# First-layer RMS factors computed from the transposed input instead of a second, token-major load of x

A Trainium2 kernel in Tile, reviewed for correctness before it was run.

## The reference

~~~python
import math
import jax, jax.numpy as jnp
from jax import lax
import numpy as np
D_MODEL = 1024
BATCH = 1
SEQ = 512
DEPTH = 2
HEAD_DIM = 64
N_HEADS_DSWA = 8
DSWA_GROUPS = ((128, 1), (512, 4), (2048, 16))
N_HEADS_DIFF = 4
DIFF_VDIM = 2 * HEAD_DIM
WIDTH_DSWA = N_HEADS_DSWA * HEAD_DIM
WIDTH_DIFF = N_HEADS_DIFF * DIFF_VDIM
MIX_WIDTH = WIDTH_DSWA + WIDTH_DIFF
IN_SPLITS = (WIDTH_DSWA,) * 4 + (WIDTH_DIFF,) * 4
IN_COLS = sum(IN_SPLITS)
ROPE_THETA = 500000.0
ROPE_DIM = HEAD_DIM // 4
PLE_DIM = 256
Q_BLOCK = 128
RMS_EPS = 1e-6
SUBLN_EPS = 1e-5
kernel_name = "hymba_dswa_diffattn_ple"
def rmsnorm(x, g, eps=RMS_EPS):
    xf = x.astype(jnp.float32)
    y = xf * lax.rsqrt(jnp.mean(xf * xf, axis=-1, keepdims=True) + eps)
    return (y * g.astype(jnp.float32)).astype(x.dtype)
def rope_partial(x, pos):
    half = ROPE_DIM // 2
    inv = jnp.power(ROPE_THETA, -jnp.arange(half, dtype=jnp.float32) * (2.0 / ROPE_DIM))
    ang = pos.astype(jnp.float32)[:, None] * inv[None, :]
    cos, sin = jnp.cos(ang), jnp.sin(ang)
    xr = x[..., :ROPE_DIM].astype(jnp.float32)
    x1, x2 = xr[..., :half], xr[..., half:]
    rot = jnp.concatenate([x1 * cos - x2 * sin, x2 * cos + x1 * sin], axis=-1).astype(x.dtype)
    return jnp.concatenate([rot, x[..., ROPE_DIM:]], axis=-1)
def dilated_window_group(q, k, v, window, dilation):
    b, h, s, dh = q.shape
    w = window // dilation
    unit = w * dilation
    sp = -(-s // unit) * unit
    L = sp // dilation
    nb = L // w
    def to_blocks(t):
        t = jnp.pad(t, ((0, 0), (0, 0), (0, sp - s), (0, 0)))
        t = t.reshape(b, h, L, dilation, dh).swapaxes(2, 3)
        return t.reshape(b, h, dilation, nb, w, dh)
    def with_prev(t):
        prev = jnp.pad(t[:, :, :, :-1], ((0, 0), (0, 0), (0, 0), (1, 0), (0, 0), (0, 0)))
        return jnp.concatenate([prev, t], axis=4)
    qb = to_blocks(q)
    kc = with_prev(to_blocks(k))
    vc = with_prev(to_blocks(v))
    sc = jnp.einsum('bhrnqd,bhrnkd->bhrnqk', qb, kc).astype(jnp.float32) * (dh ** -0.5)
    i = jnp.arange(w)[:, None]
    j = jnp.arange(2 * w)[None, :]
    dist = w + i - j
    band = (dist >= 0) & (dist <= w)
    mask = band[None] & ((jnp.arange(nb)[:, None, None] > 0) | (j >= w)[None])
    sc = jnp.where(mask, sc, -jnp.inf)
    m = jnp.max(sc, axis=-1, keepdims=True)
    e = jnp.exp(sc - m)
    den = jnp.sum(e, axis=-1)
    o = jnp.einsum('bhrnqk,bhrnkd->bhrnqd', e, vc.astype(jnp.float32)) / den[..., None]
    lse = m[..., 0] + jnp.log(den)
    def from_blocks(t):
        rest = t.shape[5:]
        t = t.reshape((b, h, dilation, L) + rest).swapaxes(2, 3)
        return t.reshape((b, h, sp) + rest)[:, :, :s]
    return from_blocks(o), from_blocks(lse)
def dilated_attention(q, k, v):
    outs, lses = [], []
    for window, dilation in DSWA_GROUPS:
        o, lse = dilated_window_group(q, k, v, window, dilation)
        outs.append(o)
        lses.append(lse)
    wts = jax.nn.softmax(jnp.stack(lses, axis=0), axis=0)
    return jnp.sum(wts[..., None] * jnp.stack(outs, axis=0), axis=0).astype(q.dtype)
def diff_attention(q, k, v, lam, lambda_init, subln_gain):
    b, h, _, s, dh = q.shape
    nq = s // Q_BLOCK
    qb = q.reshape(b, h, 2, nq, Q_BLOCK, dh).transpose(3, 0, 1, 2, 4, 5)
    kpos = jnp.arange(s)
    def block(args):
        qblk, idx = args
        qpos = idx * Q_BLOCK + jnp.arange(Q_BLOCK)
        sc = jnp.einsum('bhcqd,bhckd->bhcqk', qblk, k).astype(jnp.float32) * (dh ** -0.5)
        causal = kpos[None, :] <= qpos[:, None]
        pr = jax.nn.softmax(jnp.where(causal, sc, -jnp.inf), axis=-1)
        a = pr[:, :, 0] - lam * pr[:, :, 1]
        return jnp.einsum('bhqk,bhkd->bhqd', a.astype(v.dtype), v)
    o = lax.map(block, (qb, jnp.arange(nq)))
    o = o.transpose(1, 2, 0, 3, 4).reshape(b, h, s, DIFF_VDIM)
    return rmsnorm(o, subln_gain, SUBLN_EPS) * (1.0 - lambda_init)
def hybrid_layer(h, p_i, layer_idx, norm_gain, w_in, w_out, lq1, lk1, lq2, lk2,
                 subln_gain, ple_norm_gain, w_ple_gate, w_ple):
    b, s, _ = h.shape
    pos = jnp.arange(s)
    u = rmsnorm(h, norm_gain) @ w_in
    qa, ka, va, ga, qd, kd, vd, gd = jnp.split(u, list(np.cumsum(IN_SPLITS)[:-1]), axis=-1)
    def heads_a(t):
        return t.reshape(b, s, N_HEADS_DSWA, HEAD_DIM).transpose(0, 2, 1, 3)
    qa_h = rope_partial(heads_a(qa), pos)
    ka_h = rope_partial(heads_a(ka), pos)
    oa = dilated_attention(qa_h, ka_h, heads_a(va))
    oa = oa.transpose(0, 2, 1, 3).reshape(b, s, WIDTH_DSWA)
    def heads_b(t):
        return t.reshape(b, s, N_HEADS_DIFF, 2, HEAD_DIM).transpose(0, 2, 3, 1, 4)
    qd_h = rope_partial(heads_b(qd), pos)
    kd_h = rope_partial(heads_b(kd), pos)
    vd_h = vd.reshape(b, s, N_HEADS_DIFF, DIFF_VDIM).transpose(0, 2, 1, 3)
    lambda_init = 0.8 - 0.6 * math.exp(-0.3 * layer_idx)
    lam = (jnp.exp(jnp.sum(lq1.astype(jnp.float32) * lk1.astype(jnp.float32)))
           - jnp.exp(jnp.sum(lq2.astype(jnp.float32) * lk2.astype(jnp.float32)))
           + lambda_init)
    od = diff_attention(qd_h, kd_h, vd_h, lam, lambda_init, subln_gain)
    od = od.transpose(0, 2, 1, 3).reshape(b, s, WIDTH_DIFF)
    y = jnp.concatenate([oa * jax.nn.silu(ga), od * jax.nn.silu(gd)], axis=-1) @ w_out
    h = h + y
    gate = jax.nn.sigmoid(rmsnorm(h, ple_norm_gain) @ w_ple_gate)
    return h + (p_i @ w_ple) * gate
def setup_inputs(seed: int = 0) -> dict:
    key = jax.random.key(seed)
    ks = jax.random.split(key, 16)
    f32 = jnp.float32
    nrm = lambda k, shape, scale: jax.random.normal(k, shape, f32) * scale
    return {
        "x": nrm(ks[0], (BATCH, SEQ, D_MODEL), 1.0),
        "p": nrm(ks[1], (DEPTH, BATCH, SEQ, PLE_DIM), 1.0),
        "attn_norm_gain": 1.0 + nrm(ks[2], (DEPTH, D_MODEL), 0.02),
        "w_in": nrm(ks[3], (DEPTH, D_MODEL, IN_COLS), D_MODEL ** -0.5),
        "w_out": nrm(ks[4], (DEPTH, MIX_WIDTH, D_MODEL), MIX_WIDTH ** -0.5),
        "lambda_q1": nrm(ks[5], (DEPTH, HEAD_DIM), 0.1),
        "lambda_k1": nrm(ks[6], (DEPTH, HEAD_DIM), 0.1),
        "lambda_q2": nrm(ks[7], (DEPTH, HEAD_DIM), 0.1),
        "lambda_k2": nrm(ks[8], (DEPTH, HEAD_DIM), 0.1),
        "subln_gain": 1.0 + nrm(ks[9], (DEPTH, DIFF_VDIM), 0.02),
        "ple_norm_gain": 1.0 + nrm(ks[10], (DEPTH, D_MODEL), 0.02),
        "w_ple_gate": nrm(ks[11], (DEPTH, D_MODEL, D_MODEL), D_MODEL ** -0.5),
        "w_ple": nrm(ks[12], (DEPTH, PLE_DIM, D_MODEL), 0.5 * PLE_DIM ** -0.5),
        "final_norm_gain": 1.0 + nrm(ks[13], (D_MODEL,), 0.02),
    }
def reference(x, p, attn_norm_gain, w_in, w_out, lambda_q1, lambda_k1, lambda_q2,
              lambda_k2, subln_gain, ple_norm_gain, w_ple_gate, w_ple, final_norm_gain):
    h = x
    for i in range(DEPTH):
        h = hybrid_layer(h, p[i], i, attn_norm_gain[i], w_in[i], w_out[i],
                         lambda_q1[i], lambda_k1[i], lambda_q2[i], lambda_k2[i],
                         subln_gain[i], ple_norm_gain[i], w_ple_gate[i], w_ple[i])
    return rmsnorm(h, final_norm_gain)
_drawn_inputs = setup_inputs
def setup_inputs(seed=0):
    import zlib
    import numpy as np
    out = dict(_drawn_inputs(seed))
    spreads = {}
    factors = {'attn_norm_gain': 3.275,
     'subln_gain': 6.817,
     'ple_norm_gain': 8.0,
     'final_norm_gain': 2.745}
    for name, (base, spread) in spreads.items():
        noise = np.random.default_rng([zlib.crc32(name.encode()), seed]).standard_normal(out[name].shape)
        drawn = base * np.exp(spread * noise) if base else spread * noise
        out[name] = __import__('jax').numpy.asarray(drawn.astype(out[name].dtype))
    for name, factor in factors.items():
        out[name] = (out[name] * factor).astype(out[name].dtype)
    return out
~~~

## The kernel before

This version passed the check below.

Parts that the change does not touch are left out, as marked.

~~~python
import bisect
import math
import numpy as np
import concourse.bass as bass
from concourse import mybir
from concourse.masks import make_identity
F32 = mybir.dt.float32
F32R = mybir.dt.float32r
AF = mybir.ActivationFunctionType
OP = mybir.AluOpType
PSUM = bass.MemoryType.PSUM
DRAM = bass.MemoryType.DRAM
D = 1024
S = 512
DEPTH = 2
HD = 64
PLE = 256
T = S // 128
KB = D // 128
ROPE_THETA = 500000.0
ROPE_DIM = 16
NEG = -1.0e30
EPS = 1e-6
SUB_EPS = 1e-5
QOFF = [0, 128, 384, 768]
UNITS = 48
def const_tables():
# ... lines 28 to 41 left out
    dist = 384 + r - k
    mult = (((dist >= 0) & (dist <= 128)).astype(np.int64) + ((dist >= 0) & (dist % 4 == 0))
            + ((dist >= 0) & (dist % 16 == 0)))
    ma = np.where(mult > 0, 8.0 * np.log(np.maximum(mult, 1)), NEG).astype(np.float32)
    md = np.where(dist >= 0, 0.0, NEG).astype(np.float32)
    return np.ascontiguousarray(np.stack([c, s, ma, md], axis=1))
# ... lines 48 to 67 left out
class Machine:
    def __init__(self, nc):
        self.log, self.call = [], 0
        self.eng = {"PE": nc.tensor, "ACT": nc.scalar, "DVE": nc.vector, "POOL": nc.gpsimd, "SP": nc.sync}
    def proxy(self, e):
        return Proxy(self, e)
    @staticmethod
    def region(ap):
# ... lines 76 to 89 left out
        runs = [off]
        for st, n in free[:-1]:
            if st:
                runs = [r + st * i for r in runs for i in range(n)]
        n = free[-1][1] if free[-1][0] else 1
        m = 0
        for r in runs:
            m |= ((1 << n) - 1) << r
        return (p0 // 32, (p0 + np_ + 31) // 32), m
    def add(self, e, op, args, kw):
        outs = [args[0]] + ([kw["accum_out"]] if kw.get("accum_out") is not None else [])
        ins = [a for a in list(args[1:]) + [v for k, v in kw.items() if k != "accum_out"]
               if hasattr(a, "ap") and hasattr(a, "offset")]
        self.log.append((e, op, args, kw, outs, ins, self.call))
    @staticmethod
    def cost(e, op, args, kw):
# ... lines 106 to 109 left out
        aps = [a for a in args[1:] if hasattr(a, "ap")]
        acc = kw.get("accum_out") is not None
        if e == "PE":
            if op == "transpose":
# ... lines 114 to 117 left out
        if e == "ACT":
            by_row = any(hasattr(kw.get(k), "ap") for k in ("scale", "bias"))
            t = 0.18 + 0.00084 * n + (0.19 if acc else 0.0) + (0.1 if by_row else 0.0)
        elif e == "DVE":
            two = sum(a.space != PSUM and a.free_size() == n for a in aps) >= 2
# ... lines 123 to 128 left out
            else:
                t = 0.15 + 0.00106 * n + (0.08 if acc else 0.0)
        else:
            t = 0.6 if n <= 1 else 1.0 if n <= 8 else 0.1 + 0.0026 * n
        return t, t + 0.08
    def accesses(self, x):
        e, op, args, kw, outs, ins, call = x
        todo = []
        for aps, w in ((ins, False), (outs, True)):
            for a in aps:
                if a.space == DRAM and not a.name.startswith("hsave"):
# ... lines 140 to 150 left out
        if e == "PE":
            todo.append(((outs[0].name, "sums"), 1, True))
        return todo
    def schedule(self):
# ... lines 155 to 164 left out
        N = len(nodes)
# ... lines 166 to 173 left out
        for i, n in enumerate(nodes):
            dep = set()
            for j in n:
                todo = self.accesses(log[j])
                for k, m, w in todo:
                    for p, mp, wp in seen.get(k, ()):
                        if (w or wp) and mp & m:
                            dep.add(p)
                for k, m, w in todo:
                    lst = seen.setdefault(k, [])
# ... lines 184 to 228 left out
            if isinstance(done[i], tuple):
                t = max([t] + landed[-8:-7])
                free[e] = t + busy[i]
                dma = max(dma, t + 1.4) + done[i][1] / 230e3
                fin = dma + 0.6
                landed.append(fin)
            else:
                fin = t + done[i]
            for s in succ[i]:
                if eng[s] == "PE":
                    r = t + busy[i] if e == "PE" else fin + MARGIN
                else:
                    r = fin
                ready_at[s] = max(ready_at[s], r)
                left[s] -= 1
                if not left[s]:
                    waiting[eng[s]].append(s)
        self.model = (max(free.values()), order, nodes, eng, busy, preds)
        return [j for _, _, i in order for j in nodes[i]]
    def replay(self):
        for i in self.schedule():
            e, op, args, kw = self.log[i][:4]
            getattr(self.eng[e], op)(*args, **kw)
class Proxy:
    def __init__(self, machine, e):
        self.machine, self.e = machine, e
    def __getattr__(self, op):
        def call(*args, **kw):
            self.machine.add(self.e, op, args, kw)
        return call
START = 8.0
MARGIN = 1.5
SEQ = ["vd", "d0", "d1", "va", "a0", "a1", "gd", "ga", "o0", "o1", "p0", "p1"]
QD = [7.6, 8.6, 9.6, 10.6, 11.6, 12.6, 13.6, 14.6]
QA = [19.6, 20.6, 21.6, 22.6, 23.6, 24.6, 25.6, 26.6]
LT, LP, LO = 1.5, 2.15, 1.3
PASSES = ((0, 0), (0, 1), (1, 0))
TO = [0, 512, 896, 1152]
def trunk(tc, x, p, w_in, w_out, w_gate, w_ple, final_gain, tables, xt, gt, lams, sub, out):
    nc = tc.nc
    x2 = x.rearrange("b s d -> (b s) d")
    out2 = out.rearrange("b s d -> (b s) d")
    M = Machine(nc)
    ACT, DVE, POOL, SPQ, PE = (M.proxy(e) for e in ("ACT", "DVE", "POOL", "SP", "PE"))
    mm = PE.matmul
    with tc.tile_pool(name="sb", bufs=1) as sb, tc.tile_pool(name="ps", bufs=1, space=PSUM) as psp, \
            tc.tile_pool(name="dr", bufs=1, space=DRAM) as drp:
        XY = [sb.tile([128, 16 * 512], F32R, name=f"xy{i}") for i in range(2)]
        NPAIR = 5
        RING = sb.tile([128, NPAIR, 2, 2, 512], F32R, name="ring")
        NSTG = 3
        STG = sb.tile([128, NSTG, 2, 512], F32, name="stg")
        QK = sb.tile([128, 2, 6, 512], F32R, name="qk")
        NT = sb.tile([128, 3, 512], F32R, name="nt")
        FR = sb.tile([128, 12 * 512], F32, name="fr")
        PT = sb.tile([128, 2, 1280], F32R, name="pt")
        OF = sb.tile([128, 8, 512], F32, name="of")
        MISC = sb.tile([128, 3, 512], F32, name="misc")
        CT = sb.tile([128, 4, 512], F32, name="ct")
        CR = sb.tile([128, 3, 512], F32, name="cr")
        GT = sb.tile([128, DEPTH * 2 * KB], F32, name="gt")
        IDT = sb.tile([128, 128], F32, name="idt")
        ST = sb.tile([128, 192], F32, name="st")
        hsave = drp.tile([D, S], F32, name="hsave")
        BANK = [psp.tile([128, 512], F32, name=f"b{i}") for i in range(8)]
        C, SN, MA, MD = (CT[:, i, :] for i in range(4))
        NHALF = ST[:, 0:4]
        LAM = [ST[:, 4 + l:5 + l] for l in range(DEPTH)]
        GSUB = [ST[:, 8 + l:9 + l] for l in range(DEPTH)]
        SS = ST[:, 16:32]
        RS = ST[:, 32:36]
        RS0 = ST[:, 136:140]
        VAR = ST[:, 36:40]
        RF = ST[:, 140:144]
        DST = ST[:, 40:56]
        HST = ST[:, 64:128]
        C0, SN0, RB = (CR[:, i, :] for i in range(3))
        FRB = FR.rearrange("p (b n) -> p b n", n=512)
        def HC(kb):
# ... lines 308 to 310 left out
        XN = H
        SQ = [FRB[:, 8 + i, :] for i in range(2)]
        ACC = FRB[:, 10, :]
        PB = [FR[:, 1280 * i:1280 * (i + 1)] for i in range(3)]
        RT = [[FR[:, 3840 + 1024 * i + 512 * j:3840 + 1024 * i + 512 * (j + 1)] for j in range(2)]
# ... lines 316 to 323 left out
        GN = [OF[:, 2 * i:2 * i + 2, :].rearrange("p a n -> p (a n)") for i in range(2)]
        PTF = OF[:, 4:6, :]
        TH = [OF[:, 6 + i, :] for i in range(2)]
        GP = [OF[:, 2 + i, :] for i in range(2)]
        PLT = [PT[:, i, 0:1024].rearrange("p (k n) -> p k n", k=2) for i in range(2)]
# ... lines 329 to 331 left out
        NWARM = 14
# ... lines 333 to 335 left out
        def move(dst, src):
            SPQ.dma_start(dst.bitcast(F32), src.bitcast(F32))
        loads = []
        def add_pair(t, us, src, hi, lo, eng):
# ... lines 340 to 342 left out
        def emit_loads():
            order = sorted(range(len(loads)), key=lambda i: loads[i][:2])
            for n, i in enumerate(order):
                t, us, src, hi, lo, eng = loads[i]
                st = stage(n)
                def load(st=st, src=src):
                    SPQ.dma_start(st, src)
                def high(st=st, hi=hi):
                    ACT.activation(hi, st, AF.Copy)
                def low(k, st=st, hi=hi, lo=lo, eng=eng):
                    eng[k].tensor_sub(lo[:, k], st[:, k], hi[:, k])
                if n <= NSTG:
                    at(-10, 54.05 + 0.1 * n, load)
# ... lines 356 to 362 left out
        def chunk(s0, src, k0=0):
            slots = {}
            for r in range(4):
# ... lines 366 to 369 left out
                if s0 == 0:
                    t, us = -10, 62.0 + 0.05 * r
                    eng = [DVE, POOL]
                else:
                    t, us = (s0 - 1.5, 0.0) if r == 0 else (s0 - 1 + 0.25 * r, 0.1)
                    eng = [POOL, POOL] if r < 3 else [DVE, POOL]
                add_pair(t, us, src[row], RING[:, slot, 0], RING[:, slot, 1], eng)
            def w(lo, kb):
                return RING[:, slots[kb // 2], lo, kb % 2, :]
            return w
        nunit = [0]
        def unit(s, w, ureg, kind, idx, done, k0=0, cols=slice(0, 512), length=1.0):
            o = BANK[nunit[0] % 2][:, cols]
            nunit[0] += 1
            def part(i):
                kb = (i + k0) % KB
                for n, (ul, wl) in enumerate(PASSES):
                    if kind == "tok":
                        a, b = UT(ureg, ul, kb)[:, idx * 128:(idx + 1) * 128], w(wl, kb)[:, cols]
                    else:
                        a, b = w(wl, kb)[:, idx * 128:(idx + 1) * 128], UT(ureg, ul, kb)
                    mm(o, a, b, start=(i == 0 and n == 0), stop=(i == KB - 1 and n == 2))
            for i in range(KB):
                pe(s + length * i / 8, 0.648 * length, part, i)
            done(s + 0.99 * length, o)
        def units_by_rows(s0, w, ureg, dones):
            o = [BANK[0], BANK[1], bank(), bank()]
            def part(r, t):
                for kb in (2 * r, 2 * r + 1):
                    for n, (ul, wl) in enumerate(PASSES):
                        mm(o[t], UT(ureg, ul, kb)[:, t * 128:(t + 1) * 128], w(wl, kb),
                           start=(kb == 0 and n == 0), stop=(kb == KB - 1 and n == 2))
            for r in range(4):
                for t in range(T):
                    pe(s0 + r + 0.25 * t, 1.362, part, r, t)
            for t in range(T):
                dones[t](s0 + 3.2 + 0.25 * t, o[t])
        def split(kb, reg, g):
            gain = GT[:, g * KB + kb:g * KB + kb + 1]
            ACT.activation(UT(reg, 0, kb), HC(kb), AF.Copy, scale=gain)
            DVE.scalar_tensor_tensor(UT(reg, 1, kb), HC(kb), gain, UT(reg, 0, kb), op0=OP.mult, op1=OP.subtract)
        def squares(kb):
            to = SQ[kb % 2] if kb else ACC
            ACT.activation(to, HC(kb), AF.Square)
            if kb:
                POOL.tensor_add(ACC, ACC, to)
        def factors(tt, scale):
            b = {}
            def tr():
                b[0] = bank()
                for t in range(T):
                    PE.transpose(b[0][:, t * 128:(t + 1) * 128], ACC[:, t * 128:(t + 1) * 128], IDT)
            def f():
                DVE.tensor_reduce(VAR, b[0].rearrange("p (t n) -> p t n", n=128), axis=mybir.AxisListType.X, op=OP.add)
                DVE.tensor_scalar(VAR, VAR, scale / D, scale * EPS, op0=OP.mult, op1=OP.add)
                POOL.tensor_tensor(RS, VAR, NHALF, op=OP.pow)
            pe(tt, 0.436, tr)
            at(tt, 0.1, f)
        def spread(tt, rs, rot):
            b = {}
            def tr():
                b[0] = bank()
                for t in range(T):
                    PE.transpose(b[0][:, t * 128:(t + 1) * 128], rs[:, t:t + 1].to_broadcast([128, 128]), IDT)
            def f():
                ACT.activation(RB, b[0], AF.Copy)
                if rot:
                    DVE.tensor_mul(C0, C, b[0])
                    DVE.tensor_mul(SN0, SN, b[0])
            pe(tt, 0.436, tr)
            at(tt, 0.1, f)
        def sumsq(t, h):
            ACT.activation(GP[h], H(t, h), AF.Square, scale=1.0 / 32, accum_out=SS[:, 2 * t + h:2 * t + h + 1])
        def rstd(t, to=RS):
            DVE.tensor_scalar(VAR[:, t:t + 1], SS[:, 2 * t:2 * t + 1], SS[:, 2 * t + 1:2 * t + 2],
                              EPS, op0=OP.add, op1=OP.add)
            POOL.tensor_tensor(to[:, t:t + 1], VAR[:, t:t + 1], NHALF[:, 0:1], op=OP.pow)
        def xn(t, h, gain):
            DVE.scalar_tensor_tensor(XN(t, h), H(t, h), RF[:, t:t + 1],
                                     gain[:, 512 * h:512 * (h + 1)], op0=OP.mult, op1=OP.mult)
        def load_gain(i, src):
            SPQ.dma_start(GN[i], src.partition_broadcast(128))
        def setup():
            DVE.memset(PT[:, 0, 0:512].bitcast(F32), 0.0)
            DVE.memset(NHALF, -0.5)
            for i in range(2):
                for e in range(2):
                    POOL.memset(QK[64 - 64 * e:128 - 64 * e, i, 4 + e].bitcast(F32), 0.0)
            ACT.activation(ST[:, 132:136], NHALF, AF.Exp)
            make_identity(nc, IDT)
        def load_gt():
            SPQ.dma_start(GT, gt)
        def load_xt(r):
            SPQ.dma_start(FRB[:, 2 * r:2 * r + 2, :], xt[:, 2 * r:2 * r + 2, :])
        def xt_hi(kb):
            ACT.activation(UT(0, 0, kb), FRB[:, kb, :], AF.Copy, scale=GT[:, kb:kb + 1])
        def xt_lo(kb):
            DVE.scalar_tensor_tensor(UT(0, 1, kb), FRB[:, kb, :], GT[:, kb:kb + 1], UT(0, 0, kb),
                                     op0=OP.mult, op1=OP.subtract)
        X0 = [FR[:, 4096:5120], FR[:, 5120:6144], GN[0], GN[1]]
        def load_x(t):
            SPQ.dma_start(X0[t], x2[t * 128:(t + 1) * 128, :])
        def x_sumsq(t, h):
            v = X0[t][:, 512 * h:512 * h + 512]
            acc = SS[:, 2 * t + h:2 * t + h + 1]
            if h:
                ACT.activation(v, v, AF.Square, scale=1.0 / 32, accum_out=acc)
            else:
                DVE.tensor_tensor_reduce(v, v, v, scale=1.0 / D, scalar=0.0, op0=OP.mult, op1=OP.add,
                                         accum_out=acc)
        def warm_up():
            b = bank()
            for i in range(NWARM):
                mm(b, PT[:, 0, 0:128], PT[:, 0, 0:512], start=(i == 0), stop=(i == NWARM - 1))
        def load_tables(i):
            SPQ.dma_start(CT[:, 2 * i:2 * i + 2, :], tables[:, 2 * i:2 * i + 2, :])
        LR = MISC[:, 0, :].rearrange("p (l a d) -> p l a d", l=DEPTH, a=4)
        def load_lambdas():
            SPQ.dma_start(MISC[:, 0, :], lams.partition_broadcast(128))
            SPQ.dma_start(ST[:, 8:8 + DEPTH], sub)
        def lambdas():
            tmp = ST[:, 128:132]
            prod = MISC[:, 2, 0:256].rearrange("p (l c d) -> p l c d", l=DEPTH, c=2)
            DVE.tensor_mul(prod, LR[:, :, 0::2, :], LR[:, :, 1::2, :])
            DVE.tensor_reduce(tmp, MISC[:, 2, 0:256].rearrange("p (c d) -> p c d", d=HD),
                              axis=mybir.AxisListType.X, op=OP.add)
            ACT.activation(tmp, tmp, AF.Exp)
            for l in range(DEPTH):
                li = 0.8 - 0.6 * math.exp(-0.3 * l)
                DVE.scalar_tensor_tensor(LAM[l], tmp[:, 2 * l + 1:2 * l + 2], -li,
                                         tmp[:, 2 * l:2 * l + 1], op0=OP.add, op1=OP.subtract)
                DVE.tensor_scalar(GSUB[l], GSUB[l], 0.5 * (1.0 - li), None, op0=OP.mult)
        def st(us, f, *a):
            at(-10, 60 + us, f, *a)
        st(-9, setup)
        st(-8.5, load_gt)
        for r in range(4):
            st(-6 + 0.1 * r, load_xt, r)
        at(0, 0.5, load_tables, 0)
        at(0, 0.6, load_tables, 1)
        at(0, 0.7, load_lambdas)
        at(3.5, 0, lambdas)
        pe(-3, 6.0, warm_up)
        for kb in range(KB):
            st(2.0 + 0.1 * kb, xt_hi, kb)
            st(2.05 + 0.1 * kb, xt_lo, kb)
        for t in range(T):
            st(3.0 + 0.3 * t, load_x, t)
            for h in range(2):
                st(3.1 + 0.3 * t, x_sumsq, t, h)
            st(3.2 + 0.3 * t, rstd, t, RS0)
        spread(2.5, RS0, True)
        nP = [0]
        nst = [0]
        def softmax_rows(b, pr, e, mask):
            r = {}
            buf = QK[:, pr % 2]
            q, k1, k2 = buf[:, e], buf[:, 2 + e], buf[:, 4 + e]
            def qk(i):
                if i == 0:
                    r["P"] = PB[nP[0] % 3]
                    nP[0] += 1
                    s = HST[:, 16 * (nst[0] % 4):16 * (nst[0] % 4) + 16]
                    nst[0] += 1
                    r["m"], r["d"], r["r"] = (s[:, 4 * j:4 * j + 4] for j in range(3))
                if i in (0, 2, 3):
                    r["b"] = bank()
                o = r["b"][:, 128:384] if i == 1 else r["b"][:, 0:(i + 1) * 128]
                r[i] = o
                n = (i + 1) * 128
                mm(o, q[:, i * 128:(i + 1) * 128], k1[:, 0:n], start=True, stop=False)
                mm(o, q[:, i * 128:(i + 1) * 128], k2[:, 0:n], start=False, stop=True)
            def pq(i):
                return r["P"][:, QOFF[i]:QOFF[i] + (i + 1) * 128]
            def mx(i):
                DVE.tensor_tensor_reduce(pq(i), r[i], mask[:, 512 - (i + 1) * 128:], scale=-0.125,
                                         scalar=3.0e38, op0=OP.add, op1=OP.min,
                                         accum_out=r["m"][:, i:i + 1])
            def ex(i):
                ACT.activation(pq(i), pq(i), AF.Exp, bias=r["m"][:, i:i + 1], scale=-1.0,
                               accum_out=r["d"][:, i:i + 1])
            def rec():
                DVE.reciprocal(r["r"], r["d"])
            r["rec"] = rec
            for i in range(4):
                pe(b + (0.0, 0.01, 0.13, 0.26)[i], (0.11, 0.22, 0.33, 0.43)[i], qk, i)
                at(b + (0.01, 0.01, 0.13, 0.26)[i], 0.1 + 0.05 * i, mx, i)
                at(b + 0.26, (0.3, 0.7, 1.2, 1.8)[i], ex, i)
            r["pq"] = pq
            return r
        def transposed(tb, r):
            bk = {}
            W, O = [512, 384, 384], [0, 512, 896]
# ... lines 563 to 577 left out
        def head_a(l, B, pr, e, vreg):
            b = B + QA[2 * pr + e]
            r = softmax_rows(b, pr, e, MA)
            def norm(i):
                ACT.activation(r["pq"](i), r["pq"](i), AF.Copy, scale=r["r"][:, i:i + 1])
            at(b + 0.26, 2.6, r["rec"])
            for i in range(4):
# ... lines 585 to 594 left out
            def ev1():
                ACT.activation(MISC[0:64, e, :], o[0][64:128, :], AF.Copy, scale=0.5)
            def ev2():
                DVE.scalar_tensor_tensor(OF[64 * e:64 * e + 64, pr, :], o[0][0:64, :], 0.5, MISC[0:64, e, :],
                                         op0=OP.mult, op1=OP.add)
            for j in range(4):
                pe(b + LP + 0.05 * j, (0.432, 0.324, 0.216, 0.216)[j], pv, j)
            at(b + LP + 0.15, 0.1, ev1)
            at(b + LP + 0.15, 0.65, ev2)
        def head_d(l, B, pr, vreg):
# ... lines 605 to 607 left out
            def lam():
                r2["rec"]()
                DVE.scalar_tensor_tensor(r2["r"], r1["d"], LAM[l], r2["r"], op0=OP.mult, op1=OP.mult)
                DVE.scalar_tensor_tensor(r1["r"], r1["d"], SUB_EPS, r1["d"], op0=OP.mult, op1=OP.mult)
            def comb(i):
                DVE.scalar_tensor_tensor(r1["pq"](i), r2["pq"](i), r2["r"][:, i:i + 1], r1["pq"](i),
                                         op0=OP.mult, op1=OP.add)
            at(b + 0.26, 2.6, lam)
            for i in range(4):
# ... lines 617 to 638 left out
            def sq(i):
                ACT.activation(jk, ot[:, i, :], AF.Square, accum_out=DST[:, i:i + 1])
            def rs():
                DVE.scalar_tensor_tensor(DST[:, 4:8], DST[:, 0:4], 1.0 / 128, r1["r"], op0=OP.mult, op1=OP.add)
                POOL.tensor_tensor(DST[:, 8:12], DST[:, 4:8], NHALF, op=OP.pow)
            def sc():
                DVE.tensor_mul(ot, ot, DST[:, 8:12].unsqueeze(2).to_broadcast([128, 4, 128]))
# ... lines 646 to 649 left out
            def ev3():
                ACT.activation(OF[:, 4 + pr, :], o[2], AF.Copy, scale=GSUB[l])
            for i in range(4):
                pe(b + LP + 0.07 * i, 0.218 * (i + 1), pv, i)
# ... lines 654 to 663 left out
        SHUF = list(range(8, 16)) + list(range(8)) + list(range(16, 32))
        nrt = [0]
        def qk_done(pr, isk):
            def done(t, o):
# ... lines 668 to 674 left out
                def rot2():
                    POOL.tensor_mul(r[0][1], r[0][1], SN0)
                    POOL.tensor_add(r[0][0], r[0][0], r[0][1])
                def hi():
                    ACT.activation(NT[:, 2 * isk], r[0][0], AF.Copy)
# ... lines 680 to 703 left out
        def v_done(view, nh, rs):
            def done(t, o):
                src = o.rearrange("p (h d) -> p h d", h=nh)
                def hi():
                    ACT.activation(view[:, :, 0, :], src, AF.Copy, scale=rs)
                def lo():
                    DVE.scalar_tensor_tensor(view[:, :, 1, :], src, rs, view[:, :, 0, :],
                                             op0=OP.mult, op1=OP.subtract)
                at(t, 0.05, hi)
                at(t, 0.6, lo)
            return done
        def gate_done(kb, ureg, lo_from):
            def done(t, o):
                sg = MISC[:, 2, :]
                def f():
                    g = RT[1][kb % 2]
                    DVE.tensor_mul(g, o, RB)
                    ACT.activation(sg, g, AF.Tanh, scale=0.5)
                    DVE.scalar_tensor_tensor(sg, sg, 1.0, g, op0=OP.add, op1=OP.mult)
                def g():
                    DVE.tensor_mul(OF[:, kb, :], OF[:, kb, :], sg)
# ... lines 725 to 733 left out
        def wout_done(kb, reg, g):
            def done(s, o):
                def add():
                    DVE.tensor_add(HC(kb), HC(kb), o)
                at(s, 0.05, add)
                at(s, 0.7, split, kb, reg, g)
                at(s, 1.3, squares, kb)
            return done
        def ple_c_done(kb, r, reg, g):
            def done(s, o):
                th, gp = TH[kb % 2], GP[kb % 2]
                def f():
                    DVE.tensor_mul(gp, o, RB)
                    ACT.activation(th, gp, AF.Tanh, scale=0.5)
                    DVE.scalar_tensor_tensor(th, th, 1.0, r[0], op0=OP.add, op1=OP.mult)
                def add():
                    DVE.tensor_add(HC(kb), HC(kb), th)
                def save():
                    SPQ.dma_start(hsave[kb * 128:(kb + 1) * 128, :], HC(kb))
                at(s, 0.05, f)
                at(s, 1.3, add)
                at(s, 2.0, split, kb, reg, g)
                at(s, 2.6, squares, kb)
                at(s, 2.7, save)
            return done
        def ple_done(t, h, r, ht, cols=slice(0, 512)):
            def done(s, o):
                th = TH[t % 2][:, cols]
                hh = H(t, h)[:, cols]
                def f():
                    ACT.activation(th, o, AF.Tanh, scale=RS[:, t:t + 1])
                    DVE.scalar_tensor_tensor(th, th, 1.0, r[0][:, cols], op0=OP.add, op1=OP.mult)
                def g():
                    DVE.tensor_add(hh, ht[0][:, cols], th)
# ... lines 768 to 772 left out
        def last_norm(s):
            a, b = slice(0, 256), slice(256, 512)
            acc = [SS[:, 8 + i:9 + i] for i in range(3)]
            t = T - 1
            def first():
                DVE.tensor_scalar(acc[0], SS[:, 2 * t:2 * t + 1], EPS, None, op0=OP.add)
            def half_sumsq(i):
                c = (a, b)[i]
                DVE.tensor_tensor_reduce(TH[t % 2][:, c], H(t, 1)[:, c], H(t, 1)[:, c], scale=1.0 / D,
                                         scalar=acc[i], op0=OP.mult, op1=OP.add, accum_out=acc[i + 1])
            def gained():
                POOL.tensor_mul(XN(t, 0), H(t, 0), GN[0][:, 0:512])
                POOL.tensor_mul(XN(t, 1)[:, a], H(t, 1)[:, a], GN[0][:, 512:768])
            def scale():
                POOL.tensor_tensor(RF[:, t:t + 1], acc[2], NHALF[:, 0:1], op=OP.pow)
            def finish():
                rows = slice(t * 128, (t + 1) * 128)
                DVE.tensor_scalar(XN(t, 1)[:, a], XN(t, 1)[:, a], RF[:, t:t + 1], None, op0=OP.mult)
                SPQ.dma_start(out2[rows, 512:768], XN(t, 1)[:, a])
                ACT.activation(XN(t, 0), XN(t, 0), AF.Copy, scale=RF[:, t:t + 1])
                ACT.dma_start(out2[rows, 0:512], XN(t, 0))
                DVE.scalar_tensor_tensor(XN(t, 1)[:, b], H(t, 1)[:, b], RF[:, t:t + 1], GN[0][:, 768:1024],
                                         op0=OP.mult, op1=OP.mult)
                SPQ.dma_start(out2[rows, 768:1024], XN(t, 1)[:, b])
            at(s, 0.1, first)
            at(s + 0.495, 1.8, half_sumsq, 0)
            at(s + 0.495, 1.9, gained)
            at(s + 0.99, 1.8, half_sumsq, 1)
            at(s + 0.99, 1.9, scale)
            at(s + 0.99, 2.0, finish)
        for l in range(DEPTH):
            B = UNITS * l
            X, Y = l % 2, 1 - l % 2
            wi = w_in[l]
            at_of = {name: B + 4 * i for i, name in enumerate(SEQ)}
            def qk_chunk(name, g):
# ... lines 809 to 812 left out
            def v_chunk(name, view, nh):
                s0 = at_of[name]
                w = chunk(s0, wi[CHUNK[name]])
                dones = [v_done(view(Y, t), nh, (RS if l else RS0)[:, t:t + 1]) for t in range(T)]
                if name == SEQ[0]:
                    units_by_rows(s0, w, X, dones)
# ... lines 819 to 826 left out
            def o_chunk(name, h):
                s0 = at_of[name]
                w = chunk(s0, w_out[l, h], 4)
                for c in range(4):
                    unit(s0 + c, w, Y, "col", c, wout_done(4 * h + c, X, 2 * l + 1), 4)
                if h:
                    factors(s0 + 4.45, 4.0 if l else 1.0)
                    if l == 0:
                        spread(s0 + 4.8, RS, False)
            def p_chunk(name, h):
                s0 = at_of[name]
                w = chunk(s0, w_gate[l, h])
                for t in range(T):
                    r, ht = {}, {}
                    def ple_mm(t=t, r=r, l=l):
                        r[0] = bank()
                        n = 0
                        tt = slice(t * 128, (t + 1) * 128)
                        for kb in range(2):
                            for ul, wl in PASSES:
                                if l == 0:
                                    a, b = QK[:, h, 2 * wl + kb, tt], PLT[ul][:, kb, :]
                                else:
                                    a, b = PLT[ul][:, kb, tt], QK[:, h, 2 * wl + kb, :]
                                mm(r[0], a, b, start=(n == 0), stop=(n == 5))
                                n += 1
# ... lines 853 to 870 left out
                    if h:
                        def fin(t=t):
                            rstd(t, RF)
                            for k in range(2):
                                xn(t, k, GN[0])
                                SPQ.dma_start(out2[t * 128:(t + 1) * 128, 512 * k:512 * k + 512], XN(t, k))
                        at(e, 2.6, fin)
                if h and l + 1 < DEPTH:
                    factors(s0 + 5.4, 1.0)
                    spread(s0 + 6.3, RS, True)
            for name in SEQ:
                if name == "vd":
# ... lines 883 to 887 left out
                elif name[0] == "a":
                    qk_chunk(name, int(name[1]))
                elif name == "gd":
                    g_chunk(name, 4)
                elif name == "ga":
                    g_chunk(name, 0)
                elif name[0] == "o":
                    o_chunk(name, int(name[1]))
                else:
                    p_chunk(name, int(name[1]))
            for pr in range(4):
                head_d(l, B, pr, Y)
                for e in range(2):
                    head_a(l, B, pr, e, Y)
            def reload(t, l=l):
                SPQ.dma_start(FRB[:, 2 * t:2 * t + 2, :], xt[:, 2 * t:2 * t + 2, :] if l == 0 else
                              hsave[256 * t:256 * t + 256].rearrange("(b p) n -> p b n", p=128))
            for t in range(T):
                at(B + 29.6 + 0.1 * t, 0, reload, t)
            def load_p(l=l):
                SPQ.dma_start(PTF, p[l])
            def p_hi(kb):
                ACT.activation(PLT[0][:, kb, :], PTF[:, kb, :], AF.Copy, scale=0.5)
            def p_lo(kb):
                DVE.scalar_tensor_tensor(PLT[1][:, kb, :], PTF[:, kb, :], 0.5, PLT[0][:, kb, :],
                                         op0=OP.mult, op1=OP.subtract)
            at(B + 33.0, 0, load_p)
            for kb in range(2):
                at(B + 35.3 + 0.3 * kb, 0.1, p_hi, kb)
                at(B + 35.3 + 0.3 * kb, 0.65, p_lo, kb)
            if l + 1 == DEPTH:
                at(B + 33.2, 0, load_gain, 0, final_gain)
            for h in range(2):
                add_pair(B + 36.4 + 2 * h, 0, w_ple[l, h, 0], QK[:, h, 0:2], QK[:, h, 2:4], [POOL, POOL])
        emit_loads()
        with tc.manual_schedule():
            plan.run(M)
            M.replay()
_INS = ["x", "p", "w_in", "w_out", "w_ple_gate", "w_ple", "final_norm_gain"]
def layout(name, a):
    a = np.asarray(a)
    if name == "p":
        a = a[:, 0].transpose(0, 2, 1).reshape(DEPTH, 2, 128, S).transpose(0, 2, 1, 3)
    elif name in ("w_in", "w_out", "w_ple_gate", "w_ple"):
        if name == "w_in":
            qa, ka, va, ga, qd, kd, vd, gd = np.split(a, 8, axis=2)
            cols = [c[:, :, 256 * g:256 * g + 256] for q, k in ((qa, ka), (qd, kd)) for g in range(2) for c in (q, k)]
            a = np.concatenate(cols + [va, ga, vd, gd], axis=2)
        d, k, n = a.shape
        a = a.reshape(d, k // 256, 2, 128, n // 512, 512).transpose(0, 4, 1, 3, 2, 5)
    return np.ascontiguousarray(a)
CHUNK = {"a0": 0, "a1": 1, "d0": 2, "d1": 3, "va": 4, "ga": 5, "vd": 6, "gd": 7}
def kernel(**inputs):
    import concourse.bacc as _bacc
    import concourse.tile as _tile
    from concourse.bass_utils import run_bass_kernel_spmd as _run
    nc = _bacc.Bacc("TRN2", target_bir_lowering=False, num_devices=1, dynamic_dma_scratch_size=1024)
    arrays, args = {}, []
    for name in _INS + ["tables", "xt", "gt", "lams", "sub"]:
        if name == "xt":
            a = np.ascontiguousarray(np.asarray(inputs["x"])[0].T.reshape(KB, 128, S).transpose(1, 0, 2))
        elif name == "gt":
            a = np.stack([np.asarray(inputs[v]) for v in ("attn_norm_gain", "ple_norm_gain")], axis=1)
            a = np.ascontiguousarray(a.reshape(DEPTH * 2 * KB, 128).T)
        elif name == "lams":
            a = np.ascontiguousarray(np.stack([np.asarray(inputs[f"lambda_{v}"]) for v in ("q1", "k1", "q2", "k2")],
                                              axis=1).reshape(DEPTH * 4 * HD))
        elif name == "sub":
            a = np.ascontiguousarray(np.asarray(inputs["subln_gain"]).T)
        else:
            a = const_tables() if name == "tables" else layout(name, inputs[name])
        arrays[f"in_{name}_dram"] = a
        args.append(nc.dram_tensor(f"in_{name}_dram", a.shape, mybir.dt.from_np(a.dtype),
                                   kind="ExternalInput").ap())
    args.append(nc.dram_tensor("out_0_dram", (1, S, D), F32, kind="ExternalOutput").ap())
    with _tile.TileContext(nc) as tc:
        trunk(tc, *args)
    r = _run(nc, [arrays], core_ids=[0])
    return r.results[0]["out_0_dram"]
~~~

## The change

The first layer's normalisation factors used to need a second, token-major copy of x, with four 512 KiB loads and eight row-wise square sums. The new version drops that input and reuses the transposed x already in `FRB`. `squares` accumulates over the eight feature blocks, and `factors` transposes and reduces the result and writes the reciprocal root to `RS0` through its new `to` argument. `spread` then broadcasts `RS0` into `RB`, `C0` and `SN0` as before, at a later slot in the plan.

~~~diff
--- before.py
+++ after.py
@@ -263,11 +263,10 @@
 QA = [19.6, 20.6, 21.6, 22.6, 23.6, 24.6, 25.6, 26.6]
 LT, LP, LO = 1.5, 2.15, 1.3
 PASSES = ((0, 0), (0, 1), (1, 0))
 TO = [0, 512, 896, 1152]
-def trunk(tc, x, p, w_in, w_out, w_gate, w_ple, final_gain, tables, xt, gt, lams, sub, out):
+def trunk(tc, p, w_in, w_out, w_gate, w_ple, final_gain, tables, xt, gt, lams, sub, out):
     nc = tc.nc
-    x2 = x.rearrange("b s d -> (b s) d")
     out2 = out.rearrange("b s d -> (b s) d")
     M = Machine(nc)
     ACT, DVE, POOL, SPQ, PE = (M.proxy(e) for e in ("ACT", "DVE", "POOL", "SP", "PE"))
     mm = PE.matmul
@@ -412,18 +411,18 @@
             to = SQ[kb % 2] if kb else ACC
             ACT.activation(to, HC(kb), AF.Square)
             if kb:
                 POOL.tensor_add(ACC, ACC, to)
-        def factors(tt, scale):
+        def factors(tt, scale, to=RS):
             b = {}
             def tr():
                 b[0] = bank()
                 for t in range(T):
                     PE.transpose(b[0][:, t * 128:(t + 1) * 128], ACC[:, t * 128:(t + 1) * 128], IDT)
             def f():
                 DVE.tensor_reduce(VAR, b[0].rearrange("p (t n) -> p t n", n=128), axis=mybir.AxisListType.X, op=OP.add)
                 DVE.tensor_scalar(VAR, VAR, scale / D, scale * EPS, op0=OP.mult, op1=OP.add)
-                POOL.tensor_tensor(RS, VAR, NHALF, op=OP.pow)
+                POOL.tensor_tensor(to, VAR, NHALF, op=OP.pow)
             pe(tt, 0.436, tr)
             at(tt, 0.1, f)
         def spread(tt, rs, rot):
             b = {}
@@ -465,19 +464,8 @@
             ACT.activation(UT(0, 0, kb), FRB[:, kb, :], AF.Copy, scale=GT[:, kb:kb + 1])
         def xt_lo(kb):
             DVE.scalar_tensor_tensor(UT(0, 1, kb), FRB[:, kb, :], GT[:, kb:kb + 1], UT(0, 0, kb),
                                      op0=OP.mult, op1=OP.subtract)
-        X0 = [FR[:, 4096:5120], FR[:, 5120:6144], GN[0], GN[1]]
-        def load_x(t):
-            SPQ.dma_start(X0[t], x2[t * 128:(t + 1) * 128, :])
-        def x_sumsq(t, h):
-            v = X0[t][:, 512 * h:512 * h + 512]
-            acc = SS[:, 2 * t + h:2 * t + h + 1]
-            if h:
-                ACT.activation(v, v, AF.Square, scale=1.0 / 32, accum_out=acc)
-            else:
-                DVE.tensor_tensor_reduce(v, v, v, scale=1.0 / D, scalar=0.0, op0=OP.mult, op1=OP.add,
-                                         accum_out=acc)
         def warm_up():
             b = bank()
             for i in range(NWARM):
                 mm(b, PT[:, 0, 0:128], PT[:, 0, 0:512], start=(i == 0), stop=(i == NWARM - 1))
@@ -512,14 +500,12 @@
         pe(-3, 6.0, warm_up)
         for kb in range(KB):
             st(2.0 + 0.1 * kb, xt_hi, kb)
             st(2.05 + 0.1 * kb, xt_lo, kb)
-        for t in range(T):
-            st(3.0 + 0.3 * t, load_x, t)
-            for h in range(2):
-                st(3.1 + 0.3 * t, x_sumsq, t, h)
-            st(3.2 + 0.3 * t, rstd, t, RS0)
-        spread(2.5, RS0, True)
+        for kb in range(KB):
+            st(4.0 + 0.5 * kb, squares, kb)
+        factors(3.2, 1.0, RS0)
+        spread(3.5, RS0, True)
         nP = [0]
         nst = [0]
         def softmax_rows(b, pr, e, mask):
             r = {}
@@ -922,9 +908,9 @@
         emit_loads()
         with tc.manual_schedule():
             plan.run(M)
             M.replay()
-_INS = ["x", "p", "w_in", "w_out", "w_ple_gate", "w_ple", "final_norm_gain"]
+_INS = ["p", "w_in", "w_out", "w_ple_gate", "w_ple", "final_norm_gain"]
 def layout(name, a):
     a = np.asarray(a)
     if name == "p":
         a = a[:, 0].transpose(0, 2, 1).reshape(DEPTH, 2, 128, S).transpose(0, 2, 1, 3)
~~~

## The check

The check is the build for the chip, then a run in the instruction-level simulator with its race detector on. The run must end, and the outputs must be finite and agree with the reference within bounds. The ways it can end:

A. it passes
B. a data race: two accesses to the same memory (SBUF, PSUM or DRAM) that nothing orders, a PSUM bank conflict among them
C. a semaphore race: a wait that different increments can meet, or an increment or clear that is not ordered with a wait and can change what the wait sees
D. deadlock or hang: instructions wait on each other for ever, whether the build finds the cycle, the simulator stops, or the run times out
E. NaN or inf turns up in an output or on the way
F. wrong values: finite, but they differ from the reference by more than the check allows
G. a read of memory that was never written or still holds another tile's data, or an access out of bounds
H. the build refuses the kernel: no space, an operand or instruction that the hardware rules do not allow, or a check of the builder such as low-precision accumulation
I. the chip stops the program with an error

## The review, before the run

**Order of `RS0` (least trusted).** `RS0 = ST[:, 136:140]` now has one writer: `POOL.tensor_tensor(to, VAR, NHALF, op=OP.pow)` inside `factors.f`. The plan places it with `at(tt, 0.1, f)`, where `tt` is 3.2.

Its first reader is the value projection `vd`. For layer 0, `at_of["vd"]` is 0 and `name == SEQ[0]`, so the chunk goes through `units_by_rows`. That calls `dones[t](s0 + 3.2 + 0.25 * t, o[t])`, and `v_done` places `at(t, 0.05, hi)` and `at(t, 0.6, lo)`.

- t=0: `hi` at (3.2, 0.05), `lo` at (3.2, 0.6)
- writer `f`: (3.2, 0.1)
- t=1: `hi` at (3.45, 0.05), after the matmul part at 3.25

Both events at 3.2 carry the identical position. However the hidden plan maps positions to time, 0.05 sorts before 0.1. Token block 0's `hi` therefore enters the log before `RS0` is written.

The scheduler cannot repair this. `Machine.add` collects the `scale=` operand as an input, and `schedule` draws edges only from earlier log entries. It sees a read with no producer and a later write, so it keeps the read first. The semaphores then faithfully preserve the wrong order, so this is not a race.

No visible code writes columns 136 to 139 earlier. `NHALF` is 0:4, `HST` 64:128, the lambda scratch 128:132, the Exp warm-up 132:136 and `RF` 140:144. The simulator's unwritten memory is NaN, so `ACT.activation(view[:, :, 0, :], src, AF.Copy, scale=rs)` writes NaN into V's high part for tokens 0–127. `lo` has a valid `rs` but subtracts that NaN. Every causal query row multiplies this block, so the NaN spreads to the whole output.

The old code wrote `RS0` through `rstd` at `st(3.2 + 0.3 * t)`, in the start-up phase and ahead of `spread(2.5, ...)`. The move to 3.2 lost that lead.

**PSUM banks (second doubt).** `bank()` is hidden. `units_by_rows` takes two banks per layer while the plan is being built. At run time the old start took two more (`warm_up`, `spread`); the new one takes three. If `bank()` rotates over six banks, the seventh call wraps to `o[2]` of the open layer-0 accumulation. Its last part is at 3.5, the same position as the new `spread`. The transposes would then replace a live partial sum. This cannot be settled from the text shown, and the NaN comes earlier.

**Checked and sound.**
- Layout: `load_xt` and `reload` both fill `FRB[:, 2r:2r+2]` in feature blocks, matching `HC(kb)`. ACC is [feature partition, token], and transpose plus row sum gives the sum of squares per token.
- Numerics: `scale / D` and `scale * EPS` with scale 1.0 give mean square plus 1e-6, and the power is -0.5.
- `squares` run at (-10, 64.0 to 67.5), after the xt loads and ahead of `factors` in the plan. The two SQ buffers alternate, and the scheduler's read/write edges order their reuse.
- SQ and ACC occupy columns 4096–5631 of FR. They overlap `RT`, first used by the `d0` units after position 4, and tracked accesses order that.
- `C0`, `SN0` and `RB` are written at 3.5, and their first user is past position 4.
- `VAR` and `RS` are not in use by another group at this time. The default `to=RS` leaves the later `factors` calls unchanged.
- `trunk`'s arguments match the shortened `_INS`. `xt` still reads `inputs["x"]` directly.
- No new engine operation or dtype appears, so a build refusal is unlikely.

Placing `factors` at position 2.5, for example, would put the write ahead of the first `hi`. The bank count would still need checking.

Chances: A 0.09, B 0.02, C 0.01, D 0.02, E 0.53, F 0.09, G 0.21, H 0.02, I 0.01.

Forecast: E.

## The result

The version read memory that it had not written, or went out of bounds.

~~~text
RuntimeError: Attempt to read data for sbuf tensor st_77 (id: 20) accessed memory that's uninitialized
~~~

## The repair

A later version passed the same check. Against the failing version:

~~~diff
--- before.py
+++ after.py
@@ -460,19 +460,19 @@
             SPQ.dma_start(GT, gt)
         def load_xt(r):
             SPQ.dma_start(FRB[:, 2 * r:2 * r + 2, :], xt[:, 2 * r:2 * r + 2, :])
         def xt_hi(kb):
             ACT.activation(UT(0, 0, kb), FRB[:, kb, :], AF.Copy, scale=GT[:, kb:kb + 1])
         def xt_lo(kb):
             DVE.scalar_tensor_tensor(UT(0, 1, kb), FRB[:, kb, :], GT[:, kb:kb + 1], UT(0, 0, kb),
                                      op0=OP.mult, op1=OP.subtract)
         def warm_up():
-            b = bank()
+            b = BANK[7]
             for i in range(NWARM):
                 mm(b, PT[:, 0, 0:128], PT[:, 0, 0:512], start=(i == 0), stop=(i == NWARM - 1))
         def load_tables(i):
             SPQ.dma_start(CT[:, 2 * i:2 * i + 2, :], tables[:, 2 * i:2 * i + 2, :])
         LR = MISC[:, 0, :].rearrange("p (l a d) -> p l a d", l=DEPTH, a=4)
         def load_lambdas():
             SPQ.dma_start(MISC[:, 0, :], lams.partition_broadcast(128))
             SPQ.dma_start(ST[:, 8:8 + DEPTH], sub)
         def lambdas():
@@ -497,20 +497,20 @@
         at(0, 0.6, load_tables, 1)
         at(0, 0.7, load_lambdas)
         at(3.5, 0, lambdas)
         pe(-3, 6.0, warm_up)
         for kb in range(KB):
             st(2.0 + 0.1 * kb, xt_hi, kb)
             st(2.05 + 0.1 * kb, xt_lo, kb)
         for kb in range(KB):
             st(4.0 + 0.5 * kb, squares, kb)
-        factors(3.2, 1.0, RS0)
-        spread(3.5, RS0, True)
+        factors(2.8, 1.0, RS0)
+        spread(3.05, RS0, True)
         nP = [0]
         nst = [0]
         def softmax_rows(b, pr, e, mask):
             r = {}
             buf = QK[:, pr % 2]
             q, k1, k2 = buf[:, e], buf[:, 2 + e], buf[:, 4 + e]
             def qk(i):
                 if i == 0:
                     r["P"] = PB[nP[0] % 3]
~~~

## Which parts matter

Each of these was run through the same check:

- only the part of the repair at lines 469 to 469 (from `b = bank()`) of the failing version: read memory that it had not written, or went out of bounds, as before

## Why

**The fault.** The change leaves one writer for `RS0 = ST[:, 136:140]`: `POOL.tensor_tensor(to, VAR, NHALF, op=OP.pow)` inside `factors.f`. The call `factors(3.2, 1.0, RS0)` puts it in the plan by `at(tt, 0.1, f)`, at position 3.2 with offset 0.1.

The first reader is the layer-0 `vd` value projection. There `s0` is 0, so `units_by_rows` calls `dones[t](s0 + 3.2 + 0.25 * t, o[t])`. For t=0, `v_done` then places `at(t, 0.05, hi)` at position 3.2 with offset 0.05. At the same position, 0.05 comes before 0.1.

`hi` therefore enters `Machine.log` first. It runs `ACT.activation(view[:, :, 0, :], src, AF.Copy, scale=rs)` with `rs` equal to `RS0[:, 0:1]`.

`schedule` takes each dependency from entries logged earlier. For this read it finds no earlier writer, and it makes the later write wait for the read. The wrong order is thus fixed by the dependencies.

No visible line writes columns 136 to 139 before this point, so the simulator stops at the read. The message names `st_77`, the tile called `st`. It gives no column, so `RS0` as the exact range is deduced from the code. In the version before, `rstd(t, RS0)` ran in the start-up phase, ahead of these readers.

**The repair.** `factors(2.8, 1.0, RS0)` removes the cause. Its `f` is now at 2.8 with offset 0.1, ahead of every `hi` at 3.2 and later. The write is logged first, and each read gets an edge from it. This is a cure: the factor is present when it is used.

The part that was run supports this. With only `b = BANK[7]` applied, the same failure remained, so at least one of the two position lines is needed to remove it. Moving `spread` alone would place its read of `RS0` before the write, so the `factors` line is the one required by the code. That line alone is not run.

`spread(3.05, RS0, True)` has no part in this error. At 3.5 it already came after the write. Moving it keeps it close behind `factors` and before the `qk` units that use `C0` and `SN0`.

`b = BANK[7]` answers a different hazard. `units_by_rows` calls `bank()` twice per layer while the plan is built, four calls in all. At run time `warm_up`, `factors` and `spread` would make calls five, six and seven.

If `bank()` rotates over six banks, the seventh is `o[2]` of layer 0, whose last part is at 3.5. At either 3.5 or 3.05 `spread` would overwrite a live sum. Giving `warm_up` a fixed bank returns the count to six, as in the version that passed. The body of `bank()`, and perhaps other calls to it, are among the lines left out, so this is an inference.

**Not settled.** The position lines without the bank line were not run, so it is not shown whether a second failure was waiting. The way `plan` turns position and offset into an order is also not visible. Any rule that orders events at an equal position by their offsets puts 0.05 before 0.1.

## On a chip

The order is fixed by the generated dependencies, so on a chip `hi` would also scale token block 0 by whatever SBUF held. By the code, `lo` later computes `src * rs` minus that `hi` with the correct `rs`, so a modest finite leftover would be largely compensated wherever both parts are used, while a NaN or very large leftover would ruin V. This rests on the code alone: nothing shown states what SBUF holds at start, and the lines that consume V are left out.

## The review in hindsight

The review found the cause and worked it out correctly, but chose another letter: E instead of G. The deciding step was comparing offsets at one position: "`hi` at (3.2, 0.05), `lo` at (3.2, 0.6)" against "writer `f`: (3.2, 0.1)", and then noticing that `schedule` only draws edges from earlier log entries.

The step that went wrong came after "The simulator's unwritten memory is NaN": it traced that NaN through V to the output as the way the run would end. It assumed that the read of `RS0[:, 0:1]` would be let through. The simulator stopped at the read itself. The review had already gone through neighbouring columns of `ST` and found no visible earlier write of these, so a read of never-written memory was its own finding. That read comes before any NaN result, and the first failing event should have set the letter.

The suggested remedy, placing `factors` earlier than 3.2, is the one the repair uses. The doubt about a seventh `bank()` call matches the repair's `BANK[7]` line, though no run shows that the line was needed. The statement that `squares` run ahead of `factors` rests on an ordering inside `plan` that is not visible, but the repair agrees with it: it keeps the slots of `squares`, puts `factors` earlier still, and passes.

## What to carry to other kernels

When a change moves the producer of a small shared value to a new slot in a hand-written plan, list each consumer's slot with its offset and check that the producer sorts before the earliest one, ties included. A scheduler that derives dependencies from log order cannot repair a read logged before its write; it preserves that order. When the finding is a read of a never-written range and the check refuses such reads, as the simulator did here, the read itself fails ahead of any value it would spread; nothing shown says that a chip would stop there.
